# A change to a kernel

A Trainium2 kernel in raw Bass. Each change is traced through the code before it is run; then its result is given, and at the end why.

## The inputs

From the reference program:

~~~python
D_MODEL = 1024
BATCH = 1
SEQ = 256
DEPTH = 2
HEAD_DIM = 64
D_MIX = D_MODEL
SSM_WIDTH = D_MIX // 4
SSM_CH = 16
SSM_GROUPS = SSM_WIDTH // SSM_CH
SSM_STATE = 64
ATTN_HEADS = (D_MIX - SSM_WIDTH) // (2 * HEAD_DIM)
MLA_HEADS = ATTN_HEADS
MLA_NOPE = HEAD_DIM
MLA_ROPE = HEAD_DIM // 2
MLA_V = HEAD_DIM
MLA_Q_RANK = 192
MLA_KV_RANK = 128
NSA_HEADS = ATTN_HEADS
NSA_KV_HEADS = 2
NSA_REP = NSA_HEADS // NSA_KV_HEADS
NSA_DIM = HEAD_DIM
CMP_BLOCK = 32
CMP_STRIDE = 16
SEL_BLOCK = 64
SEL_TOPN = 8
WINDOW = 256
REL_BUCKETS = 32
REL_MAX_DIST = 128
XATTN_HEADS = 4
XATTN_DIM = D_MODEL // XATTN_HEADS
MEM_TOKENS = 256
FF_DENSE = 2816
N_EXPERTS = 8
TOP_K = 2
FF_EXPERT = 3584
Q_BLOCK = 128
ROPE_THETA = 10000.0
EPS = 1e-6
NEG_INF = -1e30
FORCE = 1e9
N_DENSE = (DEPTH + 1) // 2
N_MOE = DEPTH // 2
MLA_WIDTH = MLA_HEADS * MLA_V
NSA_WIDTH = NSA_HEADS * NSA_DIM
IN_COLS = sum(IN_SPLITS)
kernel_name = "hymba_s5_mla_nsa_moe_trunk"
~~~

The reference program's inputs, by name, type and shape:

~~~text
x: float32 [1, 256, 1024]
mem: float32 [1, 256, 1024]
w_in: float32 [2, 1024, 1778]
w_out: float32 [2, 1024, 1024]
mix_norm: float32 [2, 1024]
out_norm: float32 [2, 1024]
ssm_a_re: float32 [2, 16, 64]
ssm_a_im: float32 [2, 16, 64]
ssm_b_re: float32 [2, 16, 64, 16]
ssm_b_im: float32 [2, 16, 64, 16]
ssm_c_re: float32 [2, 16, 16, 64]
ssm_c_im: float32 [2, 16, 16, 64]
ssm_d: float32 [2, 256]
ssm_log_dt: float32 [2, 16]
ssm_w_glu: float32 [2, 256, 256]
mla_q_norm: float32 [2, 192]
mla_w_uq: float32 [2, 192, 576]
mla_kv_norm: float32 [2, 128]
mla_w_ukv: float32 [2, 128, 768]
nsa_cmp_pe: float32 [2, 2, 32, 64]
nsa_cmp_w1: float32 [2, 2, 2048, 64]
nsa_cmp_w2: float32 [2, 2, 64, 64]
rel_bias: float32 [32, 6]
xattn_norm: float32 [2, 1024]
mem_norm: float32 [2, 1024]
xattn_wq: float32 [2, 1024, 1024]
xattn_wkv: float32 [2, 1024, 2048]
xattn_wo: float32 [2, 1024, 1024]
ffn_norm: float32 [2, 1024]
dense_w_gate: float32 [1, 1024, 2816]
dense_w_up: float32 [1, 1024, 2816]
dense_w_down: float32 [1, 2816, 1024]
moe_router: float32 [1, 1024, 8]
moe_w_gate: float32 [1, 8, 1024, 3584]
moe_w_up: float32 [1, 8, 1024, 3584]
moe_w_down: float32 [1, 8, 3584, 1024]
final_norm: float32 [1024]
~~~

## The kernel

This version passes the check below. Parts that the changes do not touch are left out, as marked.

~~~python
import math
from contextlib import ExitStack
import concourse.bass as bass
from concourse import mybir
import numpy as np
ALU = mybir.AluOpType
ACT = mybir.ActivationFunctionType
AX = mybir.AxisListType
F32 = mybir.dt.float32
F32R = mybir.dt.float32r
U32 = mybir.dt.uint32
I32 = mybir.dt.int32
P = 128
D = 1024
KD = D // P
T = 256
TT = T // P
L = 2
NH = 6
# ... lines 20 to 26 left out
FD, FE = 2816, 3584
NE = 8
PIECE = 256
DENSE_PIECES, MOE_PIECES = FD // PIECE, FE // PIECE
# ... lines 31 to 33 left out
RING = 6
SLOT = 2048
COMMON = 27
DENSE_CHUNKS = 3 * DENSE_PIECES
MOE_CHUNKS = 3 * MOE_PIECES
LAYER_CHUNKS = COMMON + DENSE_CHUNKS
# ... lines 40 to 44 left out
for _n, _w in (("cols", 101), ("glu", 2 * 256), ("uq", 2 * 576), ("ukv", 768), ("w1", 2 * NPAIR * 64), ("w2", 2 * 64),
               ("bt", 2048), ("ct", 2 * 8 * 32)):
# ... lines 47 to 49 left out
C_MIX, C_OUT, C_XN, C_MEM, C_FFN = 0, 8, 16, 24, 32
# ... lines 51 to 54 left out
for _n, _w in (("ident", 128), ("cmask", 256), ("rope", 64), ("before", 128), ("ones", 128), ("iota", 256), ("iota8", 8),
               ("okc", 2), ("vcm", 6), ("half", 4), ("router", 64), ("dump", 4)):
    CS[_n] = (_at, _w)
    _at += _w
# ... lines 59 to 71 stand in the diff
               ("qn1", "act"), ("qr1", "dve"), ("bu1", "dve"), ("kn0", "act"), ("kn1", "act"), ("kn2", "act"), ("vm0", "act"),
# ... lines 73 to 77 left out
MEM_FIRST, MEM_VALUES = 7, 11
MEMK = {2: 0, 6: 1, 10: 2, 14: 3}
STATES = {1: 3, 3: 4, 5: 5, 7: 6, 9: 7}
STATES_OUT = {0: 2, 4: 3, 6: 4, 8: 5, 11: 6, 13: 7}
for _i in range(LEAD):
    _job(f"s{_i}", "dve")
for _i in range(HEADS):
    if _i + LEAD < HEADS:
        _job(f"s{_i + LEAD}", "dve")
    if _i in MEMK:
        _job(f"mk{MEMK[_i]}", "act", 7 + MEMK[_i])
    if _i in STATES:
# ... lines 90 to 95 left out
for _i in range(2):
# ... lines 97 to 99 left out
for _i in range(2, 4):
    _job(f"yT{_i}", "dve")
for _i in range(2):
# ... lines 103 to 106 left out
for _i in range(XH):
# ... lines 108 to 112 left out
for _i in range(XH):
# ... lines 114 to 116 left out
for _i in range(2):
# ... lines 118 to 138 left out
def trunk(nc, x, mem, weights, lparams, consts, onehot, relb, fgain, out, scratch, biasline, routed, expert_out, mem_cols):
    with ExitStack() as ctx:
        place = {}
        def sb(name, shape, dt=F32):
            place[name] = (nc.sbuf_base + 31) // 32 * 32
            return ctx.enter_context(nc.sbuf_tensor(name, shape, dt))
        def over(name, shape, of, at=0):
            return nc.alloc_sbuf_tensor_at(name, shape, F32R, offset=place[of] + 4 * at)
        def sem(name):
            return ctx.enter_context(nc.semaphore(name))
        ring = sb("ring", [P, RING, SLOT])
        attn = sb("attn", [P, 3 * SLOT])
        h = sb("h", [P, TT, D])
        row = sb("row", [P, TT, D])
        col = sb("col", [P, KD, T])
        memraw = sb("memraw", [P, KD, T])
# ... lines 155 to 157 left out
        big = sb("big", [P, 2, 8, T])
# ... lines 159 to 164 left out
        uT = sb("uT", [P, 2, T])
        qz = attn[:, 2 * NH * T:3 * NH * T].rearrange("p (h n) -> p h n", h=NH)
        kslT = sb("kslT", [P, T])
        kwnT = sb("kwnT", [P, T])
        vs = sb("vs", [P, TT, T])
        kc = attn[:, 3 * NH * T:4 * NH * T].rearrange("p (a b n) -> p a b n", a=2, b=3)
        pt = sb("pt", [P, 2, 512])
        xk = sb("xk", [P, KD, T])
        xv = sb("xv", [P, TT, D])
        small = sb("small", [P, 512])
# ... lines 175 to 177 left out
        kwr = sb("kwr", [P, TT, P])
        pcs = sb("pcs", [96, T])
        hid = sb("hid", [HD, 2, 32])
        hidr = sb("hidr", [HD, 96])
        vbd = sb("vbd", [96, 384])
# ... lines 183 to 188 stand in the diff
        coll = over("coll", [P, KD, T], "xk")
        xeu = [over("xeu0", [P, KD, P], "xk"), over("xeu1", [P, KD, P], "col")]
        xel = [over("xel0", [P, KD, P], "g"), over("xel1", [P, KD, P], "col", KD * P)]
# ... lines 192 to 197 stand in the diff
        to_slot = sb("to_slot", [P, 4], U32)
        from_slot = sb("from_slot", [P, 4], U32)
# ... lines 200 to 206 left out
        ident = cs("ident")
# ... lines 208 to 211 left out
        cols = lpv("cols")
# ... lines 213 to 219 left out
        rowf = row[:, :, :].rearrange("p t n -> p (t n)")
        z = rowf[:, 0:704].rearrange("p (t n) -> p t n", t=2)
# ... lines 222 to 228 stand in the diff
        coluf = colu[:, :, :].rearrange("p k n -> p (k n)")
        kTf = attn[:, NH * T:2 * NH * T]
# ... lines 231 to 233 left out
        biasrow = vm[0:NH, 0, :]
# ... lines 235 to 243 left out
        xkf = xk[:, :, :].rearrange("p k n -> p (k n)")
# ... lines 245 to 247 left out
        ss = small[:, 0:8]
        rstd = small[:, 8:16]
        gates = small[:, 16:52].rearrange("p (t n) -> p t n", t=2)
# ... lines 251 to 260 left out
        ssh = small[:, 436:440]
        top = small[:, 448:464].rearrange("p (t e) -> p t e", t=2)
# ... lines 263 to 268 stand in the diff
        landed = [sem(f"landed{i}") for i in range(RING)]
        weights_used = sem("weights_used")
        mem_landed = sem("mem_landed")
        x_landed = sem("x_landed")
        cst_landed = sem("cst_landed")
        bias_landed = sem("bias_landed")
        cols_landed = sem("cols_landed")
        lp_landed = sem("lp_landed")
        next_lp_landed = sem("next_lp_landed")
        s_scr = sem("s_scr")
# ... lines 279 to 284 stand in the diff
            return [sem(f"{name}_{l}") for l in range(L)]
        mm_done = lsem("mm_done")
        act_drained = lsem("act_drained")
        dve_drained = lsem("dve_drained")
        act_seq = sem("act_seq")
        dve_seq = sem("dve_seq")
        pool_seq = sem("pool_seq")
        pe_note = lsem("pe_note")
        ss_ready = lsem("ss_ready")
        rstd_ready = lsem("rstd_ready")
        z_ready = lsem("z_ready")
        scan_ready = lsem("scan_ready")
        ar1 = sem("ar1")
        wt_upper = lsem("wt_upper")
# ... lines 299 to 304 stand in the diff
        par_ready = lsem("par_ready")
        trig_ready = lsem("trig_ready")
        ftab_ready = lsem("ftab_ready")
        ct_ready = lsem("ct_ready")
        state_ready = lsem("state_ready")
        g_free = lsem("g_free")
        hid_ready = lsem("hid_ready")
        cmp_ready = lsem("cmp_ready")
# ... lines 313 to 321 left out
        split_done = sem("split_done")
        units_upper = sem("units_upper")
        silu_done = sem("silu_done")
        hid_done = sem("hid_done")
        hT_tr = sem("hT_tr")
        hT_done = sem("hT_done")
        ffn_added = sem("ffn_added")
# ... lines 329 to 331 left out
        moe_sems = {n: sem(f"moe_{n}") for n in MOE_COUNTS}
        moe = [ExpertPass(moe_sems, i) for i in range(2)]
        flag_again = sem("flag_again")
        final_ready = sem("final_ready")
        p_dve, p_act, p_pool, p_pe = sem("p_dve"), sem("p_act"), sem("p_pool"), sem("p_pe")
        f_dve, f_act, f_pool = sem("f_dve"), sem("f_act"), sem("f_pool")
        fg_landed = sem("fg_landed")
        zeroed = sem("zeroed")
# ... lines 340 to 346 stand in the diff
                return
            old, by, _ = JOBS[n]
            eng.wait_ge(act_drained[l] if by == "act" else dve_drained[l], DRAINS[by].index(old) + 1)
        def wait_tile(eng, l, name):
            c = JOBS[index(name)][2]
            if c is None:
                eng.wait_ge(mm_done[l], PLAIN.index(name) + 1)
            else:
                eng.wait_ge(weights_used, l * LAYER_CHUNKS + RING + c + 1)
# ... lines 356 to 360 left out
        def f32(ap):
            return ap.bitcast(F32)
        def split_product(pe, to, x_up, x_lo, w_up, w_lo, start, stop):
            pe.matmul(to, x_up, w_up, start=start, stop=False, skip_group_check=True)
            pe.matmul(to, x_up, w_lo, start=False, stop=False, skip_group_check=True)
            return pe.matmul(to, x_lo, w_up, start=False, stop=stop, skip_group_check=True)
# ... lines 367 to 380 left out
        def layer_chunk_lower(dve, l, c):
            dve.wait_ge(wt_upper[l], c + 1)
            dve.tensor_tensor(lower[:, c % RING, :], ring[:, c % RING, :], f32(upper_slot(c)), ALU.subtract).then_inc(wt_split[l], 1)
        hr = bigf[:, 0:1024].rearrange("p (b t n) -> p b t n", b=2, t=TT)
        gs = bigf[:, 2048:3072].rearrange("p (b t n) -> p b t n", b=2, t=TT)
        def third(q):
            return (q + 2) % 3
# ... lines 388 to 397 left out
        def dense_pe(pe, last_rows, last_columns):
            f0 = COMMON
            def part(i, half, n):
# ... lines 401 to 417 left out
                ins.then_inc(weights_used, 1)
            def turn(i, n):
                pe.wait_ge(hid_done, TT * n + TT)
                for f in range(2):
                    for t in range(TT):
# ... lines 423 to 431 stand in the diff
                    for t in range(TT):
                        x = slice(f * T + t * P, f * T + (t + 1) * P)
# ... lines 434 to 440 stand in the diff
                turn(i, n)
# ... lines 442 to 448 left out
            with pe.Fori(1, (DENSE_PIECES - 1) // 2) as r:
                step(0, 2 * r)
# ... lines 451 to 458 stand in the diff
        rank = bigf[:, 3120:3136].rearrange("p (t e) -> p t e", t=TT)
        oh1 = bigf[:, 3136:3152].rearrange("p (t e) -> p t e", t=TT)
# ... lines 461 to 466 left out
        before = cs("before")
        ones = cs("ones")
# ... lines 469 to 498 left out
        def moe_pe(pe, m, used, first):
# ... lines 500 to 515 left out
            def down(i, g, start=False, stop=False, final=False):
                up, lo = operands(3 * i + 2 if final else 3 * i + 4, 3 * g + (3 if final else 5))
                pe.wait_ge(m["ht"], m.at("ht", g + 1))
                for f in range(2):
                    x = slice(f * P, (f + 1) * P)
                    for nn in range(2):
                        w = slice(f * 1024 + nn * 512, f * 1024 + (nn + 1) * 512)
                        ins = split_product(pe, banks[3 + nn][:, :], htu[:, i % 2, x], htl[:, i % 2, x], up[:, w], lo[:, w],
# ... lines 524 to 530 stand in the diff
                        ins = pe.matmul(banks[5 + k // 4][:, (k % 4) * P:(k % 4 + 1) * P], row[:, t, k * P:(k + 1) * P], oh[:, t, :],
# ... lines 532 to 723 left out
        def dense_dve(dve, last_half, next_angles):
# ... lines 725 to 756 left out
            step(1, 2 * e + 1, e)
# ... lines 758 to 768 stand in the diff
            n = [0]
            def link(ins):
                n[0] += 1
                ins.then_inc(ar1, 1)
                dve.wait_ge(ar1, n[0])
# ... lines 774 to 897 left out
        def moe_pool(pool, m, tile):
            places = cs("iota")[:, tile * P:(tile + 1) * P]
            n = [0]
            def link(ins):
                n[0] += 1
                ins.then_inc(m["index"], 1)
                pool.wait_ge(m["index"], m.at("index", n[0]))
# ... lines 905 to 911 stand in the diff
            pool.tensor_tensor(choice[:, :, 1, :], sel, oh1, ALU.subtract)
# ... lines 913 to 991 left out
        def _(pe):
# ... lines 993 to 995 left out
            def turn_blocks(stage, src, tiles, t):
                for i in tiles:
                    if t == 0:
                        wait_free(pe, l, f"{stage}T{i}")
                    b = bank(f"{stage}T{i}")
                    for k in range(2):
                        f = (2 * i + k) * P
                        ins = pe.transpose(b[:, (k * TT + t) * P:(k * TT + t + 1) * P], src[:, t, f:f + P], ident)
                    if t == TT - 1:
                        finish(f"{stage}T{i}", ins)
            def transpose_rows(stage, src=row, tiles=range(4)):
                for i in tiles:
                    for t in range(TT):
                        turn_blocks(stage, src, (i,), t)
# ... lines 1010 to 1012 left out
            def features_out(name, c, x_up, x_lo, stage=None):
                up, lo = split_chunk(c)
                wait_free(pe, l, name)
                for m in range(2):
                    for k in range(KD):
                        if stage and m == 0 and k % 2 == 0:
                            wait_drained(pe, l, f"{stage}T{k // 2}")
                        w = slice(k * 256 + m * P, k * 256 + (m + 1) * P)
                        ins = split_product(pe, bank(name)[:, m * T:(m + 1) * T], up[:, w], lo[:, w],
                                            x_up[:, k, :], x_lo[:, k, :], k == 0, k == KD - 1)
                finish(name, ins)
            def half_features_out(name, c, m, x_up, x_lo):
                up, lo = split_chunk(c)
                wait_free(pe, l, name)
                for k in range(KD):
                    w = slice(k * 256 + m * P, k * 256 + (m + 1) * P)
                    ins = split_product(pe, bank(name)[:, 0:T], up[:, w], lo[:, w], x_up[:, k, :], x_lo[:, k, :],
                                        k == 0, k == KD - 1)
                finish(name, ins)
            def narrow_tokens_out(name, c, x_up, x_lo):
                up, lo = split_chunk(c)
                wait_free(pe, l, name)
                for t in range(TT):
                    for k in range(KD):
                        x, w = slice(t * P, (t + 1) * P), slice(k * 256, (k + 1) * 256)
                        ins = split_product(pe, bank(name)[:, t * 256:(t + 1) * 256], x_up[:, k, x], x_lo[:, k, x],
                                            up[:, w], lo[:, w], k == 0, k == KD - 1)
                finish(name, ins)
            def tokens_out(stage, c0, x_up, x_lo, parts=range(2)):
                for part in parts:
                    up, lo = split_chunk(c0 + part)
                    for t in range(TT):
# ... lines 1045 to 1052 left out
                            finish(name, ins)
# ... lines 1054 to 1089 stand in the diff
                    for c in range(2):
                        ins = mm(bank(name)[:, c * T:(c + 1) * T], bt[:, j, c, :], uT[:, j // 4, :], start=True, stop=True)
                    finish(name, ins)
                def state_outputs(j):
# ... lines 1094 to 1096 left out
                    mm(y, cp[:, 1, j, :], state[j % 4][:, 1, :], start=False, stop=True).then_inc(g_free[l], 1)
# ... lines 1098 to 1235 left out
                for i in range(HEADS):
                    if i + LEAD < HEADS:
                        scores(i + LEAD)
# ... lines 1239 to 1245 stand in the diff
                    wait_free(pe, l, f"pT{i}")
# ... lines 1247 to 1260 left out
                for t in range(TT):
                    for k in range(2):
                        ins = mm(bank("gl")[:, t * T:(t + 1) * T], uT[:, k, t * P:(t + 1) * P], glu[:, k, :],
# ... lines 1264 to 1274 stand in the diff
                wait_drained(pe, l, "yT3")
                tokens_out("wo0", 15, colr, xor, (1,))
# ... lines 1277 to 1322 left out
                def last_rows():
                    wait_drained(pe, l, "xw1_1")
                    transpose_rows("f", h, (2, 3))
                def last_columns():
                    pe.wait_ge(act_drained[l], len(DRAINS["act"]))
# ... lines 1328 to 1334 stand in the diff
                    moe_pe(pe, moe[0], weights_used, MOE_FIRST)
# ... lines 1336 to 1342 left out
        def _(act):
            A = act.activation
            seq = [0]
            def link(ins):
                seq[0] += 1
                ins.then_inc(act_seq, 1)
# ... lines 1349 to 1357 stand in the diff
                    for k in range(2):
                        kk = 2 * i + k
                        ins = A(to[:, kk, :], bank(f"{stage}T{i}")[:, k * T:(k + 1) * T], ACT.Copy,
                                scale=cols[:, gain + kk:gain + kk + 1])
                    ins.then_inc(tr_upper[l], 1)
            def step_lengths(l):
                A(par[:, 0, :], cols[:, C_LDT:C_LDT + 8], ACT.Exp).then_inc(trig_ready[l], 1)
            def trigonometry(l):
                act.wait_ge(par_ready[l], 1)
                A(par[:, 6, :], par[:, 1, :], ACT.Exp).then_inc(trig_ready[l], 1)
                A(par[:, 7, :], par[:, 4, :], ACT.Sin).then_inc(trig_ready[l], 1)
                A(par[:, 8, :], par[:, 5, :], ACT.Sin).then_inc(trig_ready[l], 1)
            def memory_scale():
                act.wait_ge(p_pool, 1)
                for t in range(TT):
                    A(memrows[:, t, :], memrows[:, t, :], ACT.Copy, scale=rstd[:, 6 + t:7 + t]).then_inc(p_act, 1)
            def memory_drain(i):
                act.wait_ge(p_pe, 1 + (2 if i == 0 else 4))
                A(memraw[:, 2 * i:2 * i + 2, :], banks[5 + i % 3][:, :], ACT.Copy).then_inc(p_act, 1)
            act.dma_start(lp[:, 0:LP["cols"][1]], lparams[0][:, 0:LP["cols"][1]]).then_inc(cols_landed, 16)
            act.dma_start(pt[0:33, 0, :], onehot).then_inc(bias_landed, 16)
# ... lines 1379 to 1414 stand in the diff
                if l == 0:
                    memory_drain(0)
                layer_chunk_upper(act, l, 6)
# ... lines 1418 to 1429 stand in the diff
                A(z[:, 0, 192:320], z[:, 0, 192:320], ACT.Copy, scale=rstd[:, 4:5])
                A(z[:, 1, 192:320], z[:, 1, 192:320], ACT.Copy, scale=rstd[:, 5:6]).then_inc(z_ready[l], 1)
                wait_tile(act, l, "vs")
# ... lines 1433 to 1447 stand in the diff
                wait_drained(act, l, "hid")
# ... lines 1449 to 1573 left out
        def _(dve):
            seq = [0]
            def link(ins):
                seq[0] += 1
                ins.then_inc(dve_seq, 1)
                dve.wait_ge(dve_seq, seq[0])
            def drained(ins):
                ins.then_inc(dve_drained[l], 1)
            def settled(name):
                dve.wait_ge(dve_drained[l], DRAINS["dve"].index(name) + 1)
            def tt(out, a, b, op):
                return dve.tensor_tensor(out, a, b, op)
            def squares(src, junk, to):
                return dve.tensor_tensor_reduce(junk, src, src, 1.0, 0.0, ALU.mult, ALU.add, to)
            def mean_eps(a, n, width):
                return dve.tensor_scalar(ss[:, a:a + n], ss[:, a:a + n], 1.0 / width, EPS, ALU.mult, ALU.add)
            def transposes_lower(stage, to, gain, n, tiles=range(4), up=colr):
                for i in tiles:
                    dve.wait_ge(tr_upper[l], n + i + 1)
                    for k in range(2):
                        kk = 2 * i + k
                        ins = dve.scalar_tensor_tensor(to[:, kk, :], bank(f"{stage}T{i}")[:, k * T:(k + 1) * T],
# ... lines 1596 to 1613 stand in the diff
            q = [par[:, i, :] for i in range(16)]
# ... lines 1615 to 1633 left out
            angles(0)
# ... lines 1635 to 1655 stand in the diff
                    mean_eps(6, 2, D).then_inc(p_dve, 1)
                layer_chunk_lower(dve, l, 2)
# ... lines 1658 to 1697 left out
                dve.memset(qz[64:128, 0:3, :], 0.0)
# ... lines 1699 to 1719 stand in the diff
                t1 = pt[:, 1, 0:256].rearrange("p (j n) -> p j n", j=8)
# ... lines 1721 to 1723 left out
                link(tt(t1, ct[:, 1], frb, ALU.mult))
# ... lines 1725 to 1737 stand in the diff
                    tt(tmpd[:, 0:2, :], b, f0, ALU.mult)
                    drained(tt(tmpd[:, 2:4, :], b, f1, ALU.mult))
# ... lines 1740 to 1746 left out
                dve.wait_ge(mem_back if l else mem_kept, 16)
# ... lines 1748 to 1754 stand in the diff
                    ins = dve.tensor_copy(rt[0:64, 0, v:v + 1], b[0:64, v * 45 + 30:v * 45 + 31])
# ... lines 1756 to 1760 left out
                drained(ins)
# ... lines 1762 to 1986 left out
        def _(pool):
            seq = [0]
            def link(ins):
                seq[0] += 1
                ins.then_inc(pool_seq, 1)
                pool.wait_ge(pool_seq, seq[0])
            def tt(out, a, b, op):
                return pool.tensor_tensor(out, a, b, op)
# ... lines 1995 to 1998 left out
            def tables(l, re, im, other):
                table.update(re=re, im=im, other=other)
                pool.wait_ge(trig_ready[l], 4)
                pool.tensor_copy(re[:, :, 0:1], par[:, 8, :].unsqueeze(2))
                link(pool.tensor_copy(im[:, :, 0:1], par[:, 7, :].unsqueeze(2)))
            def double(m):
# ... lines 2005 to 2011 left out
                link(tt(y, im[:, :, 0:m], a, ALU.mult))
# ... lines 2013 to 2023 stand in the diff
                    pool.wait_ge(s_scr, 16)
                    pool.dma_start(scratch[:, :, :], biasline.unsqueeze(1).broadcast_to([NH, P, 384])).then_inc(bias_spread, 16)
                    link(double(64))
                pool.wait_ge(ss_ready[l], 2)
# ... lines 2028 to 2034 stand in the diff
                    pool.dma_start(btab[:, :, :], skew).then_inc(bias_back, 16)
# ... lines 2036 to 2042 stand in the diff
                    link(tt(gg[:, 1, :], tmpp[:, 1, :], tmpp[:, 2, :], ALU.add))
                    pool.sem_inc(state_ready[l], 1)
                pool.wait_ge(ss_ready[l], 3)
                power(0, 6, rstd_ready[l])
                pool.wait_ge(ss_ready[l], 4)
                power(0, 2, rstd_ready[l])
                pool.wait_ge(ss_ready[l], 5)
# ... lines 2050 to 2133 left out
        def down(e, i):
            put(blocks(experts[e][2][i * PIECE:(i + 1) * PIECE]))
        flat = [(e, i) for e in range(len(experts)) for i in range(pieces)]
        gu(*flat[0])
        for now, after in zip(flat, flat[1:]):
# ... lines 2139 to 2207 left out
    for gi in range(16):
# ... lines 2209 to 2241 left out
~~~

## The check

Each version is built for the chip and then run in the instruction-level simulator with its race detector on. The run must end, and the outputs must be finite and agree with the reference within bounds. A version can fail by a data race, a semaphore race, a deadlock, NaN or inf, wrong values, a read of memory that it has not written, or a refusal by the build. The simulator fills memory that was never written with NaN and refuses most reads of bytes that still belong to an earlier tile.

## Change 1, to the kernel above

~~~diff
--- before.py
+++ after.py
@@ -59,13 +59,14 @@
 CSW = _at
 ROT = 5
 JOBS = []
+COLUMN_BANKS = {"hT0": 5, "hT1": 6, "hT2": 7, "hT3": 4}
 def _job(name, eng, chunk=None):
     JOBS.append((name, eng, chunk))
 for _i in range(4):
     _job(f"hT{_i}", "dve")
-for _i, (_n, _e) in enumerate((("u", "act"), ("zA", "act"), ("zB", "act"), ("q0", "dve"), ("q1", "dve"))):
+for _i, (_n, _e) in enumerate((("u", "dve"), ("zA", "act"), ("zB", "act"), ("q0", "dve"), ("q1", "dve"))):
     _job(_n, _e, _i)
-_job("ck", "act")
+_job("ck", "dve")
 _job("cv", "dve", 5)
 _job("vs", "dve", 6)
 for _n, _e in (("cqT", "act"), ("ckvT", "act"), ("kwT", "act"), ("hid", "dve"), ("bu0", "dve"), ("qn0", "act"), ("qr0", "dve"),
@@ -183,6 +184,7 @@
         xc = sb("xc", [P, TT, NH, 16])
         pc = sb("pc", [P, TT, NH, 16])
         eight = sb("eight", [P, 16])
+        rows_bc = sb("rows_bc", [P, T])
         upper = over("upper", [P, 3, SLOT], "attn")
         lower = over("lower", [P, RING, SLOT], "ring")
         colu = over("colu", [P, KD, T], "xv")
@@ -192,6 +194,7 @@
         htu = over("htu", [P, 2, 512], "big", 1024)
         htl = over("htl", [P, 2, 512], "pt")
         colr = over("colr", [P, KD, T], "col")
+        bigr = over("bigr", [P, KD, T], "big")
         memr = over("memr", [P, KD, T], "memraw")
         xor = over("xor", [P, KD, T], "big", KD * T)
         idx = sb("idx", [P, 8], U32)
@@ -222,7 +225,8 @@
         krp = rowf[:, 704:896].rearrange("p (t n) -> p t n", t=2)
         qrow = rowf[:, 896:2048].rearrange("p (t h n) -> p t h n", t=2, h=NH)
         prob = kc[:, :, :, :].rearrange("p a b n -> p (a b n)")[:, 0:1536].rearrange("p (b n) -> p b n", b=4)
-        ftab = big
+        ftab = [[big[:, 0], big[:, 1]], [col, big[:, 1]]]
+        columns = [colr, bigr]
         bigf = big[:, :, :, :].rearrange("p a b n -> p (a b n)")
         state = [g[:, 0], g[:, 1]] + [lpv("uq")[:, i * 512:(i + 1) * 512].rearrange("p (c n) -> p c n", c=2) for i in range(2)]
         colf = col[:, :, :].rearrange("p k n -> p (k n)")
@@ -263,6 +267,7 @@
         tied = small[:, 464:480]
         keep = small[:, 480:496]
         xsc = small[:, 440:442]
+        rstd_half = small[:, 496:498]
         banks = [ctx.enter_context(nc.psum_tensor(f"bank{i}", [P, 512], F32)) for i in range(8)]
         ob = [banks[5], banks[6]]
         yb = banks[7]
@@ -279,6 +284,7 @@
         s_out = sem("s_out")
         bias_spread = sem("bias_spread")
         bias_back = sem("bias_back")
+        rows_read = sem("rows_read")
         mem_kept = sem("mem_kept")
         mem_back = sem("mem_back")
         def lsem(name):
@@ -299,6 +305,10 @@
         wt_split = lsem("wt_split")
         tr_upper = lsem("tr_upper")
         row_ready = lsem("row_ready")
+        squared = lsem("squared")
+        diagonal_ready = lsem("diagonal_ready")
+        rows_spread = lsem("rows_spread")
+        dense_done = sem("dense_done")
         mem_upper = lsem("mem_upper")
         mem_split = lsem("mem_split")
         rope_ready = lsem("rope_ready")
@@ -340,7 +350,9 @@
         def index(name):
             return NAMES.index(name)
         def bank(name):
-            return banks[index(name) % ROT]
+            if name in COLUMN_BANKS:
+                return banks[COLUMN_BANKS[name]]
+            return banks[(index(name) - len(COLUMN_BANKS)) % ROT]
         def wait_free(eng, l, name):
             n = index(name) - ROT
             if n < 0:
@@ -423,9 +435,9 @@
                         c = f * T + t * P
                         ins = pe.transpose(banks[7][:, c:c + P], hr[:, i % 2, t, f * P:(f + 1) * P], ident)
                 ins.then_inc(hT_tr, 1)
-            def down(i, n, start=False, last=False):
-                q = f0 + (3 * i + 2 if last else 3 * i + 4)
-                pe.wait_ge(split_done, 3 * n + (3 if last else 5))
+            def down(i, n, start=False):
+                q = f0 + 3 * i + 4
+                pe.wait_ge(split_done, 3 * n + 5)
                 pe.wait_ge(hT_done, n + 1)
                 up, lo = upper[:, third(q), :], lower[:, q % RING, :]
                 for f in range(2):
@@ -434,7 +446,7 @@
                         for nn in range(2):
                             w = slice(f * 1024 + nn * 512, f * 1024 + (nn + 1) * 512)
                             ins = split_product(pe, banks[2 * t + nn][:, :], htu[:, i % 2, x], htl[:, i % 2, x],
-                                                up[:, w], lo[:, w], start and f == 0, last and f == 1)
+                                                up[:, w], lo[:, w], start and f == 0, False)
                 ins.then_inc(weights_used, 1)
             def step(i, n, start=False):
                 part(i + 1, 0, n + 1)
@@ -451,8 +463,20 @@
                 step(1, 2 * r + 1)
             n = DENSE_PIECES - 1
             turn(n, n)
-            down(n, n, last=True)
-            pe.wait_ge(weights_used, RING + LAYER_CHUNKS)
+            def last_down():
+                q = f0 + 3 * n + 2
+                pe.wait_ge(split_done, 3 * n + 3)
+                pe.wait_ge(hT_done, n + 1)
+                up, lo = upper[:, third(q), :], lower[:, q % RING, :]
+                for nn in range(2):
+                    for t in range(TT):
+                        for f in range(2):
+                            x = slice(f * T + t * P, f * T + (t + 1) * P)
+                            w = slice(f * 1024 + nn * 512, f * 1024 + (nn + 1) * 512)
+                            ins = split_product(pe, banks[2 * t + nn][:, :], htu[:, n % 2, x], htl[:, n % 2, x],
+                                                up[:, w], lo[:, w], False, f == 1)
+                        ins.then_inc(weights_used if (nn, t) == (1, TT - 1) else dense_done, 1)
+            return last_down
         lg = bigf[:, 3072:3088].rearrange("p (t e) -> p t e", t=TT)
         sel = bigf[:, 3088:3104].rearrange("p (t e) -> p t e", t=TT)
         comb = bigf[:, 3104:3120].rearrange("p (t e) -> p t e", t=TT)
@@ -524,7 +548,7 @@
                                             start and f == 0, stop and f == 1)
                 ins.then_inc(used, 1)
             def gather_first():
-                pe.wait_ge(row_ready[1], 6)
+                pe.wait_ge(row_ready[1], 4)
                 pe.wait_ge(m["onehot"], m.at("onehot", 1))
                 for k in range(KD):
                     for t in range(TT):
@@ -758,11 +782,13 @@
             step(DENSE_PIECES - 3, DENSE_PIECES - 3)
             step(DENSE_PIECES - 2, DENSE_PIECES - 2, chunks=1)
             units(DENSE_PIECES - 1, DENSE_PIECES - 1)
-            for c in range(2):
-                layer_chunk_lower(dve, 1, c)
-            dve.wait_ge(weights_used, RING + LAYER_CHUNKS)
-            for t in range(TT):
-                for n in range(2):
+            layer_chunk_lower(dve, 1, 0)
+            for n in range(2):
+                for t in range(TT):
+                    if (n, t) == (1, TT - 1):
+                        dve.wait_ge(weights_used, RING + LAYER_CHUNKS)
+                    else:
+                        dve.wait_ge(dense_done, 2 * n + t + 1)
                     hs = h[:, t, n * 512:(n + 1) * 512]
                     dve.tensor_tensor(hs, hs, banks[2 * t + n][:, :], ALU.add).then_inc(ffn_added, 1)
         def router_on_dve(dve):
@@ -905,7 +931,7 @@
             def load(e):
                 pool.dma_start(xr[:, e % 2, :], routed[e * P:(e + 1) * P, :]).then_inc(m[f"rows{e % 2}"], 16)
             pool.sem_inc(m["ye_free"], 1)
-            pool.wait_ge(row_ready[1], 6)
+            pool.wait_ge(row_ready[1], 4)
             pool.wait_ge(m["onehot"], m.at("onehot", 1))
             pool.tensor_scalar(over8, rank, float(P) - 0.5, None, ALU.is_lt if tile else ALU.is_ge)
             pool.tensor_copy(choice[:, :, 0, :], oh1)
@@ -1054,36 +1080,48 @@
                         elif t == TT - 1:
                             ins.then_inc(weights_used, 1)
             pe.sem_inc(weights_used, RING)
-            pe.wait_ge(p_dve, 1)
-            mm(banks[7][0:NH, 0:384], pt[0:33, 1, 0:NH], pt[0:33, 0, 0:384], start=True, stop=True).then_inc(p_pe, 1)
             pe.wait_ge(cst_landed, 16)
             def turn_memory(i):
                 if i == 0:
-                    pe.wait_ge(p_dve, 2)
+                    pe.wait_ge(rows_read, 1)
+                    pe.wait_ge(p_act, 2)
+                if i == 3:
                     pe.wait_ge(p_act, 3)
-                if i == 3:
-                    pe.wait_ge(p_act, 4)
                 for k in range(2):
                     for t in range(TT):
                         f = (2 * i + k) * P
                         ins = pe.transpose(banks[5 + i % 3][:, (k * TT + t) * P:(k * TT + t + 1) * P], memrows[:, t, f:f + P], ident)
                 ins.then_inc(p_pe, 1)
             for l in range(L):
-                pe.wait_ge(row_ready[l], 2)
-                transpose_rows("h")
-                features_out("u", 0, colr, coll, "h")
-                narrow_tokens_out("zA", 1, colr, coll)
-                narrow_tokens_out("zB", 2, colr, coll)
-                features_out("q0", 3, colr, coll)
+                xh = columns[l]
+                if l == 0:
+                    pe.wait_ge(x_landed, 16)
+                    transpose_rows("h", h)
+                    pe.wait_ge(p_dve, 1)
+                    mm(banks[3][0:NH, 0:384], pt[0:33, 1, 0:NH], pt[0:33, 0, 0:384], start=True, stop=True).then_inc(p_pe, 1)
+                else:
+                    last_down()
+                    for n in range(2):
+                        for t in range(TT):
+                            pe.wait_ge(ffn_added, 2 * n + t + 1)
+                            turn_blocks("h", h, (2 * n, 2 * n + 1), t)
+                features_out("u", 0, xh, coll, "h")
+                pe.wait_ge(diagonal_ready[l], 1)
+                for t in range(TT):
+                    ins = mm(banks[5][:, t * P:(t + 1) * P], ones, pt[:, 0, t * P:(t + 1) * P], start=True, stop=True)
+                ins.then_inc(rows_spread[l], 1)
+                narrow_tokens_out("zA", 1, xh, coll)
+                narrow_tokens_out("zB", 2, xh, coll)
+                features_out("q0", 3, xh, coll)
                 if l == 0:
                     for i in range(3):
                         turn_memory(i)
-                features_out("q1", 4, colr, coll)
+                features_out("q1", 4, xh, coll)
                 if l == 0:
                     turn_memory(3)
                 for v, name in enumerate(("ck", "cv")):
-                    half_features_out(name, 5, v, colr, coll)
-                narrow_tokens_out("vs", 6, colr, coll)
+                    half_features_out(name, 5, v, xh, coll)
+                narrow_tokens_out("vs", 6, xh, coll)
                 def state_inputs(j):
                     name = f"bu{j}"
                     wait_free(pe, l, name)
@@ -1239,7 +1277,7 @@
                     if i in MEMK:
                         if MEMK[i] == 0:
                             pe.wait_ge(mem_split[l], KD)
-                        features_out(f"mk{MEMK[i]}", MEM_FIRST + MEMK[i], colr, memr)
+                        features_out(f"mk{MEMK[i]}", MEM_FIRST + MEMK[i], xh, memr)
                     if i in STATES:
                         state_inputs(STATES[i])
                     pe.wait_ge(prob_ready[l], i + 1)
@@ -1264,11 +1302,11 @@
                                  start=(k == 0), stop=(k == 1))
                 finish("gl", ins)
                 outputs(HEADS - 1)
-                tokens_out("mv0", MEM_VALUES, colr, memr)
-                tokens_out("mv1", MEM_VALUES + 2, colr, memr, (0,))
-                pe.wait_ge(row_ready[l], 4)
+                tokens_out("mv0", MEM_VALUES, xh, memr)
+                tokens_out("mv1", MEM_VALUES + 2, xh, memr, (0,))
+                pe.wait_ge(row_ready[l], 2)
                 transpose_rows("y", row, (0, 1))
-                tokens_out("mv1", MEM_VALUES + 2, colr, memr, (1,))
+                tokens_out("mv1", MEM_VALUES + 2, xh, memr, (1,))
                 transpose_rows("y", row, (2, 3))
                 wait_drained(pe, l, "yT1")
                 tokens_out("wo0", 15, colr, xor, (0,))
@@ -1328,7 +1366,7 @@
                     pe.wait_ge(dve_drained[l], len(DRAINS["dve"]))
                 if l == 0:
                     wait_drained(pe, l, "fT1")
-                    dense_pe(pe, last_rows, last_columns)
+                    last_down = dense_pe(pe, last_rows, last_columns)
                 else:
                     wait_drained(pe, l, "fT1")
                     route_on_pe(pe, last_rows, last_columns)
@@ -1349,9 +1387,6 @@
                 act.wait_ge(act_seq, seq[0])
             def drained(ins):
                 ins.then_inc(act_drained[l], 1)
-            def scale_rows(n):
-                act.wait_ge(rstd_ready[l], n)
-                A(row[:, 0, :], h[:, 0, :], ACT.Copy, scale=rstd[:, 0:1]).then_inc(row_ready[l], 1)
             def transposes_upper(l, stage, gain, tiles=range(4), to=colr):
                 for i in tiles:
                     wait_tile(act, l, f"{stage}T{i}")
@@ -1379,36 +1414,44 @@
             act.dma_start(pt[0:33, 1, 0:NH], relb).then_inc(bias_landed, 16)
             act.wait_ge(cols_landed, 16)
             step_lengths(0)
-            act.wait_ge(x_landed, 16)
-            for t in range(TT):
-                ins = A(xkf[:, t * D:(t + 1) * D], h[:, t, :], ACT.Square, accum_out=ss[:, t:t + 1])
-            ins.then_inc(p_act, 1)
-            trigonometry(0)
+            def row_squares():
+                for t in range(TT):
+                    ins = A(row[:, t, :], h[:, t, :], ACT.Square, accum_out=ss[:, t:t + 1])
+                ins.then_inc(squared[l], 1)
             for l in range(L):
+                xh = columns[l]
                 if l:
-                    act.wait_ge(weights_used, RING + LAYER_CHUNKS)
+                    act.wait_ge(hid_done, TT * DENSE_PIECES)
                     act.wait_ge(ftab_ready[l], 1)
                     A(bigf[:, 2048:4096], rowf, ACT.Copy).then_inc(ftab_ready[l], 1)
-                    A(bigf[:, 0:2048], colf, ACT.Copy).then_inc(ftab_ready[l], 1)
-                    act.wait_ge(ftab_ready[l], 3)
-                    scale_rows(1)
+                    transposes_upper(l, "h", C_MIX, to=xh)
+                    act.wait_ge(ftab_ready[l], 2)
+                    act.wait_ge(ffn_added, 4)
+                    row_squares()
                 else:
+                    transposes_upper(l, "h", C_MIX, (0, 1))
                     layer_chunk_upper(act, 0, 0)
-                transposes_upper(l, "h", C_MIX)
-                if l == 0:
+                    transposes_upper(l, "h", C_MIX, (2, 3))
+                    trigonometry(0)
                     layer_chunk_upper(act, 0, 1)
+                    row_squares()
                 wait_tile(act, l, "u")
                 layer_chunk_upper(act, l, 2)
-                drained(A(uT[:, :, :], bank("u")[:, :], ACT.Copy))
                 wait_tile(act, l, "zA")
                 layer_chunk_upper(act, l, 3)
-                drained(A(z[:, :, 0:256], bank("zA")[:, :].rearrange("p (t n) -> p t n", t=2), ACT.Copy))
+                act.wait_ge(diagonal_ready[l], 1)
+                b = bank("zA")[:, :].rearrange("p (t n) -> p t n", t=2)
+                for t in range(TT):
+                    ins = A(z[:, t, 0:256], b[:, t, :], ACT.Copy, scale=rstd[:, t:t + 1])
+                drained(ins)
                 wait_tile(act, l, "zB")
                 layer_chunk_upper(act, l, 4)
                 b = bank("zB")[:, :].rearrange("p (t n) -> p t n", t=2)
-                A(z[:, :, 256:352], b[:, :, 0:96], ACT.Copy)
-                A(gates, b[:, :, 96:114], ACT.Tanh, scale=0.5)
-                drained(A(kwr[:, :, :], b[:, :, 114:242], ACT.Copy))
+                for t in range(TT):
+                    A(z[:, t, 256:352], b[:, t, 0:96], ACT.Copy, scale=rstd[:, t:t + 1])
+                    A(gates[:, t, :], b[:, t, 96:114], ACT.Tanh, scale=rstd_half[:, t:t + 1])
+                    ins = A(kwr[:, t, :], b[:, t, 114:242], ACT.Copy, scale=rstd[:, t:t + 1])
+                drained(ins)
                 if l == 0:
                     memory_scale()
                 layer_chunk_upper(act, l, 5)
@@ -1418,12 +1461,6 @@
                 if l == 0:
                     for i in range(1, 4):
                         memory_drain(i)
-                wait_tile(act, l, "ck")
-                for gi in range(2):
-                    b = bank("ck")[gi * 64:(gi + 1) * 64, 0:T]
-                    A(kc[0:64, 0, gi, :], b, ACT.Copy)
-                    ins = A(kc[64:128, 0, gi, 0:255], b[:, 1:256], ACT.Copy)
-                drained(ins)
                 act.wait_ge(rstd_ready[l], 2)
                 for t in range(TT):
                     A(z[:, t, 0:192], z[:, t, 0:192], ACT.Copy, scale=rstd[:, 2 + t:3 + t])
@@ -1433,15 +1470,15 @@
                 if l:
                     act.wait_ge(mem_back, 16)
                 else:
-                    act.wait_ge(p_act, 7)
+                    act.wait_ge(p_act, 6)
                 for k in range(KD):
-                    A(colr[:, k, :], memraw[:, k, :], ACT.Copy, scale=cols[:, C_MEM + k:C_MEM + k + 1]).then_inc(mem_upper[l], 1)
+                    A(xh[:, k, :], memraw[:, k, :], ACT.Copy, scale=cols[:, C_MEM + k:C_MEM + k + 1]).then_inc(mem_upper[l], 1)
                 wait_tile(act, l, "cqT")
                 A(ql[:, 0, :], bank("cqT")[:, 0:256], ACT.Copy, scale=cols[:, C_QN:C_QN + 1])
                 drained(A(ql[0:64, 1, :], bank("cqT")[0:64, 256:512], ACT.Copy, scale=cols[0:64, C_QN + 1:C_QN + 2]))
                 wait_tile(act, l, "ckvT")
                 A(ckvT[:, :], bank("ckvT")[:, 0:256], ACT.Copy, scale=cols[:, C_KVN:C_KVN + 1])
-                act.wait_ge(ftab_ready[l], 2 * l + 1)
+                act.wait_ge(ftab_ready[l], l + 1)
                 drained(A(kT[64:96, :, :], bank("ckvT")[64:96, 256:512].unsqueeze(1).broadcast_to([32, NH, T]), ACT.Copy))
                 wait_tile(act, l, "kwT")
                 drained(A(kwnT[:, :], bank("kwT")[:, 0:256], ACT.Copy))
@@ -1596,18 +1633,6 @@
                                                        cols[:, gain + kk:gain + kk + 1], f32(up[:, kk, :]),
                                                        ALU.mult, ALU.subtract)
                     drained(ins)
-            def norm_h(junk, l):
-                for t in range(TT):
-                    if l:
-                        dve.wait_ge(ffn_added, 2 * t + 2)
-                    ins = squares(h[:, t, :], junk[:, t * D:(t + 1) * D], ss[:, t:t + 1])
-                link(ins)
-                mean_eps(0, 2, D).then_inc(ss_ready[l], 1)
-            def scale_rows(n):
-                dve.wait_ge(rstd_ready[l], n)
-                if l:
-                    dve.wait_ge(ftab_ready[l], 3)
-                dve.tensor_scalar(row[:, 1, :], h[:, 1, :], rstd[:, 1:2], None, ALU.mult).then_inc(row_ready[l], 1)
             for ap, v in ((ql[64:128, 1, :], 0.0), (hid[:, :, :], 0.0), (pc[:, :, :, :], 0.0),
                           (xc[:, :, :, :], NEG)):
                 dve.memset(ap, v)
@@ -1635,21 +1660,34 @@
             dve.wait_ge(bias_landed, 32)
             dve.tensor_scalar(pt[0:33, 1, 0:NH], pt[0:33, 1, 0:NH], 8.0, None, ALU.mult).then_inc(p_dve, 1)
             for l in range(L):
+                xh = columns[l]
                 if l:
-                    norm_h(xkf, l)
-                    scale_rows(1)
+                    transposes_lower("h", coll, C_MIX, 0, up=xh)
                 else:
-                    dve.wait_ge(p_act, 1)
-                    mean_eps(0, 2, D).then_inc(ss_ready[l], 1)
-                    dve.wait_ge(rstd_ready[l], 1)
-                    for t in range(TT):
-                        dve.tensor_scalar(row[:, t, :], h[:, t, :], rstd[:, t:t + 1], None, ALU.mult).then_inc(row_ready[l], 1)
+                    transposes_lower("h", coll, C_MIX, 0, (0, 1))
+                    layer_chunk_lower(dve, l, 0)
+                    transposes_lower("h", coll, C_MIX, 0, (2, 3))
                     dve.wait_ge(p_pe, 1)
-                    dve.tensor_copy(biasrow, banks[7][0:NH, 0:384]).then_inc(p_dve, 1)
-                    layer_chunk_lower(dve, l, 0)
-                transposes_lower("h", coll, C_MIX, 0)
+                    dve.tensor_copy(biasrow, banks[3][0:NH, 0:384]).then_inc(p_dve, 1)
+                layer_chunk_lower(dve, l, 1)
+                dve.wait_ge(squared[l], 1)
+                mean_eps(0, 2, D).then_inc(ss_ready[l], 1)
+                dve.wait_ge(rstd_ready[l], 1)
+                dve.tensor_scalar(rstd_half, rstd[:, 0:2], 0.5, None, ALU.mult)
+                for t in range(TT):
+                    ins = dve.tensor_scalar(pt[:, 0, t * P:(t + 1) * P], ident, rstd[:, t:t + 1], None, ALU.mult)
+                ins.then_inc(diagonal_ready[l], 1)
+                dve.wait_ge(rows_spread[l], 1)
+                spread = dve.tensor_copy(rows_bc[:, :], banks[5][:, 0:T])
                 if l == 0:
-                    layer_chunk_lower(dve, l, 1)
+                    spread.then_inc(rows_read, 1)
+                    dve.wait_ge(rows_read, 1)
+                else:
+                    link(spread)
+                wait_tile(dve, l, "u")
+                drained(tt(uT[:, :, :], bank("u")[:, :].rearrange("p (c n) -> p c n", c=2),
+                           rows_bc[:, :].unsqueeze(1).broadcast_to([P, 2, T]), ALU.mult))
+                if l == 0:
                     dve.wait_ge(mem_landed, 16)
                     for t in range(TT):
                         link(squares(memrows[:, t, :], btabf[:, 0:D], ss[:, 6 + t:7 + t]))
@@ -1699,21 +1737,24 @@
                 dve.memset(qz[0:64, 3:6, :], 0.0)
                 wait_tile(dve, l, "q0")
                 b = bank("q0")[:, :].rearrange("p (m n) -> p m n", m=2)
-                dve.tensor_copy(qz[0:64, 0:2, :], b[0:64])
-                drained(dve.tensor_copy(qz[64:128, 3:5, :], b[64:128]))
+                r = rows_bc[:, :].unsqueeze(1).broadcast_to([P, 2, T])
+                tt(qz[0:64, 0:2, :], b[0:64], r[0:64], ALU.mult)
+                drained(tt(qz[64:128, 3:5, :], b[64:128], r[64:128], ALU.mult))
                 layer_chunk_lower(dve, l, 6)
                 rotate((krp[:, :, 64:80], krp[:, :, 80:96]), z[:, :, 320:336], z[:, :, 336:352], cos2, sin2,
                        [P, 2, 16]).then_inc(rope_ready[l], 1)
                 wait_tile(dve, l, "q1")
-                dve.tensor_copy(qz[0:64, 2, :], bank("q1")[0:64, 0:256])
-                dve.tensor_copy(qz[64:128, 5, :], bank("q1")[64:128, 0:256])
-                drained(dve.tensor_copy(kslT[:, :], bank("q1")[:, 256:512]))
-                wait_tile(dve, l, "cv")
-                for gi in range(2):
-                    b = bank("cv")[gi * 64:(gi + 1) * 64, 0:T]
-                    dve.tensor_copy(kc[0:64, 1, gi, :], b)
-                    ins = dve.tensor_copy(kc[64:128, 1, gi, 0:255], b[:, 1:256])
-                drained(ins)
+                tt(qz[0:64, 2, :], bank("q1")[0:64, 0:256], rows_bc[0:64, :], ALU.mult)
+                tt(qz[64:128, 5, :], bank("q1")[64:128, 0:256], rows_bc[64:128, :], ALU.mult)
+                drained(tt(kslT[:, :], bank("q1")[:, 256:512], rows_bc[:, :], ALU.mult))
+                for v, name in enumerate(("ck", "cv")):
+                    wait_tile(dve, l, name)
+                    for gi in range(2):
+                        x = slice(gi * 64, (gi + 1) * 64)
+                        b = bank(name)[x, 0:T]
+                        tt(kc[0:64, v, gi, :], b, rows_bc[x, :], ALU.mult)
+                        ins = tt(kc[64:128, v, gi, 0:255], b[:, 1:256], rows_bc[x, 1:256], ALU.mult)
+                    drained(ins)
                 dve.wait_ge(lp_landed, 16)
                 frb, fib = (f.unsqueeze(2).broadcast_to([P, 8, 32]) for f in (fr, fi))
                 t0 = pt[:, 0, 0:256].rearrange("p (j n) -> p j n", j=8)
@@ -1725,13 +1766,15 @@
                 tt(cp[:, 0], cp[:, 0], t0, ALU.subtract)
                 dve.scalar_tensor_tensor(cp[:, 1], cp[:, 1], -1.0, t1, ALU.mult, ALU.subtract).then_inc(ct_ready[l], 1)
                 wait_tile(dve, l, "vs")
-                drained(dve.tensor_copy(vs[:, :, :], bank("vs")[:, :].rearrange("p (t n) -> p t n", t=2)))
+                for t in range(TT):
+                    ins = dve.tensor_scalar(vs[:, t, :], bank("vs")[:, t * 256:(t + 1) * 256], rstd[:, t:t + 1], None, ALU.mult)
+                drained(ins)
                 def states(j):
                     wait_tile(dve, l, f"bu{j}")
                     if j == 0:
-                        dve.wait_ge(ftab_ready[l], 2 * l + 1)
+                        dve.wait_ge(ftab_ready[l], l + 1)
                     b = bank(f"bu{j}")[:, :].rearrange("p (c n) -> p c n", c=2)
-                    f0, f1 = (ftab[:, c, j, :].unsqueeze(1).broadcast_to([P, 2, T]) for c in range(2))
+                    f0, f1 = (ftab[l][c][:, j, :].unsqueeze(1).broadcast_to([P, 2, T]) for c in range(2))
                     if j >= 4:
                         dve.wait_ge(g_free[l], j - 3)
                     gg = state[j % 4]
@@ -1748,7 +1791,7 @@
                 for k in range(KD):
                     dve.wait_ge(mem_upper[l], k + 1)
                     dve.scalar_tensor_tensor(memr[:, k, :], memraw[:, k, :], cols[:, C_MEM + k:C_MEM + k + 1],
-                                             f32(colr[:, k, :]), ALU.mult, ALU.subtract).then_inc(mem_split[l], 1)
+                                             f32(xh[:, k, :]), ALU.mult, ALU.subtract).then_inc(mem_split[l], 1)
                 wait_tile(dve, l, "hid")
                 b = bank("hid")
                 for v in range(2):
@@ -2013,11 +2056,14 @@
                 tt(re[:, :, m:2 * m], re[:, :, m:2 * m], x, ALU.subtract)
                 return tt(im[:, :, m:2 * m], im[:, :, m:2 * m], y, ALU.add)
             for l in range(L):
+                if l == 0:
+                    tables(0, *ftab[0], kTf[:, 512:])
+                    for m in (1, 2, 4, 8):
+                        link(double(m))
                 pool.wait_ge(ss_ready[l], 1)
                 power(0, 2, rstd_ready[l])
                 if l == 0:
-                    tables(0, ftab[:, 0], ftab[:, 1], kTf[:, 512:])
-                    for m in (1, 2, 4, 8, 16, 32):
+                    for m in (16, 32):
                         link(double(m))
                     pool.wait_ge(p_dve, 3)
                     power(6, 2, p_pool)
@@ -2028,7 +2074,7 @@
                 power(2, 4, rstd_ready[l])
                 if l == 0:
                     double(128).then_inc(ftab_ready[l], 1)
-                    pool.wait_ge(p_act, 7)
+                    pool.wait_ge(p_act, 6)
                     pool.dma_start(mem_cols, memrawf).then_inc(mem_kept, 16)
                     pool.wait_ge(bias_spread, 16)
                     skew = bass.AP(scratch.tensor, 127, [[383, P], [P * 384, NH], [1, T]])
@@ -2036,7 +2082,7 @@
                 for j in range(8):
                     pool.wait_ge(scan_ready[l], j + 1)
                     gg = state[j % 4]
-                    f0, f1 = (ftab[:, c, j, :].unsqueeze(1).broadcast_to([P, 2, T]) for c in range(2))
+                    f0, f1 = (ftab[l][c][:, j, :].unsqueeze(1).broadcast_to([P, 2, T]) for c in range(2))
                     tt(tmpp[:, 0:2, :], gg, f0, ALU.mult)
                     link(tt(tmpp[:, 2:4, :], gg, f1, ALU.mult))
                     tt(gg[:, 0, :], tmpp[:, 0, :], tmpp[:, 3, :], ALU.subtract)
~~~

### Trace

1. Hunks in order.
- COLUMN_BANKS puts hT0..hT3 in banks 5, 6, 7, 4; "u" and "ck" become "dve" jobs.
- New `rows_bc` [P,256] (1 KiB), `bigr` over big[:,0], `ftab` per layer, `columns`, `rstd_half` = small[:,496:498].
- New semaphores rows_read, squared, diagonal_ready, rows_spread, dense_done.
- `bank()` becomes (index-4)%5.
- Dense: the last down product moves to `last_down`, with n outermost; the dense_dve additions follow that order, and chunk 1's split moves out.
- row_ready waits drop 6 to 4 and 4 to 2.
- PE: raw h is transposed, bias product moves to bank 3, a ones × diagonal product goes to bank 5, xh replaces colr.
- ACT, DVE, Pool: row scaling is removed and rstd is applied on drains; p_act and ftab_ready counts change; four doublings move earlier.

2. Banks. Indices: u 4, zA 5, zB 6, q0 7, q1 8, ck 9, cv 10, vs 11. Banks: u 0, zA 1, zB 2, q0 3, q1 4, ck 0. `wait_free` uses index-5: q1 waits hT3, which held bank 4; ck waits u, bank 0. zA, zB and q0 wait hT0..hT2, harmless. Is bank 3 free of the bias product before q0? DVE copies `banks[3][0:NH, 0:384]` before it issues diagonal_ready, and PE passes `pe.wait_ge(diagonal_ready[l], 1)` before zA. VectorE is a strict FIFO by the Trainium skill's TensorE page, so the copy is behind the wait. Closed.

3. Bank 5. hT0 is drained because `features_out("u", ..., "h")` waits for all four hT drains. The two start=True products use columns 0:128 and 128:256 of one bank. The Trainium skill's PSUM page says a first matmul clears bits, not data, and neither half accumulates afterwards, so both survive. Next user at l=0 is turn_memory(0), which waits rows_read 1, the increment on the copy out. At l=1 the next users are later attention outputs, behind DVE drains of q0 and later that follow the copy.

4. The diagonal: `pt[:, 0, ...] = ident * rstd[token]`; ones^T × diagonal gives rstd[n] on every partition. At l=0 pt[0:33,0] held onehot; DVE waits p_pe 1 first. At l=1 pt is htl, read by last_down; DVE has passed hT tiles that PE issued after last_down, and MATMULs complete in program order. Later t0 writes pt[:,0] after rows_spread. rows_bc is read only after rows_read or `link(spread)`, so the same-engine read-after-write has its wait.

5. Startup at l=0. PE waits cst_landed and x_landed before the h transposes. ACT lost its x_landed wait: are row_squares safe? They follow the ACT waits for hT tiles, hence x_landed through PE. ident on DVE is covered likewise. ACT order: tiles 0,1, chunk 0, tiles 2,3, trigonometry, chunk 1, squares. DVE: tiles 0,1, chunk 0, tiles 2,3, bias copy, chunk 1, squared. Pool needs trig_ready 4 (1 from step_lengths, 3 from trigonometry), issued before the squares, then ss_ready 1. No cycle.

6. p_act counts: memory_scale gives 1, 2, drain 0 gives 3, drains 1..3 give 6. turn_memory waits 2 and, for i=3, 3; both `wait_ge(p_act, 6)` match. p_dve: relb 1, bias row 2, mean_eps 3, unchanged. p_pe: bias 1, turns 2..5; drain waits 3 and 5, unchanged.
PE's zB needs chunk 2's split, after the memory squares on DVE; these need only mem_landed, so zB does not wait on itself. row_ready loses two increments per layer; the printed waits lose two each.

7. Dense end, 11 pieces. last_down has q = 27+30+2 = 59, split_done 33, hT_done 11. Pairs in order (0,0) bank 0, (0,1) bank 2, (1,0) bank 1, (1,1) bank 3. dense_done becomes 1, 2, 3 and weights_used reaches RING+60 on the fourth. DVE waits dense_done 1, 2, 3 and then RING+LAYER_CHUNKS, the same order, raising ffn_added 1..4. PE waits ffn_added 2n+t+1, then transposes h[:,t] tiles 2n, 2n+1, columns 512n..512n+511: exactly the half added. Tiles finish hT0, hT1, hT2, hT3. u in bank 0 starts after ffn_added 4. DVE's chunk 0 split precedes the additions and chunk 1 follows the hT lowers, so wt_split keeps its order.

8. Banks 4..7 at l=1 start: `turn_blocks` has no wait_free for indices 0..3. last_down waited hT_done 11 and `turn` waited hid_done 22, so the gate/up and bank 7 drains are behind. Closed.

9. big at l=1. ACT waits hid_done 22 and overwrites 2048:4096, covering gs; gs was consumed in producing hid. Then bigr 0:2048 covers hr and htu (1024:2048). Could it overwrite htu while last_down reads? ACT waits the hT tiles, which PE issues after last_down. Closed. row is copied before row_squares overwrites it, with ftab_ready 2 waited. z is written after diagonal_ready, which followed squared.

10. ftab at l=1 is [col, big[:,1]]. Pool left the real part in col (formerly copied from colf); ACT copies rowf into big[:,1]. Consumers wait l+1: 1 at l=0, 2 at l=1, matching one Pool and one ACT increment. xh is now bigr, so the memory columns no longer overwrite col. Later y uppers write col after the states have fed y. Memory columns in big[:,0] live until mv1's second part, past the old table's life. Whether a line left out uses big[:,0] as scratch there is not printed.

11. Scaling. zA, zB, kwr and vs are token-major with rstd[:,t]; tanh uses scale 0.5·rstd, and rstd_half is written before diagonal_ready. u, q0, q1, ck, cv are feature-major with rows_bc; the shifted copy pairs `b[:, 1:256]` with `rows_bc[x, 1:256]`. Is rstd[:,0:2] alive at vs? Pool's power(0,6) follows ss_ready 3 and the scans; power(2,4) and power(6,2) touch other columns. It is alive.

12. Legality and drain order. Each DVE product with `rows_bc` has one PSUM and one SBUF input starting at the same partition, so the two-SBUF-input hang and the two-PSUM-input rule do not apply. DVE drains run hT, u, q0, q1, ck, cv, vs, as in JOBS. bu0 waits vs and hid waits cv, so uT and kc are complete. Eight semaphores are added; the core has 256, of which some are reserved, and the total is not printed. 1 KiB of growth is small.

13. Forecast: no fault stands in the printed lines. The riskiest new access is the write of bigr over htu, closed by `last_down()` preceding the h transposes on PE. The remaining doubt is unseen scratch use of big[:,0] or small[:,496:498]. A pass is expected.

Verdict before the run: it passes the check (chance of passing: 77 in 100).

### Result

The version passed the check. It also gave the right result on a Trainium2 chip.

## Why change 1 passed

A near version failed with a data race:

~~~text
RaceCondition: Single-core race (core 0)
WRITE(ring) without proper synchronization with prior op READ(lower_50) which is PE instruction #2232, but this WRITE is only synchronized with PE instructions through #2224. The current op is SDMA packets on HWDGE queue of SP (qSPDynamicHW) engines 0,1,2,3,4,5,6,7,8,9,10,11,12,13,14,15 (#70 on engine 0).
Prior Instruction I-2346 :  PE Matmult out=[dt.float32@bank2_set:[[512, 128], [1, 512]]] in=[dt.float32r@lower_50_set+10240:[[12288, 128], [1, 512]], dt.float32r@htu_57_set+128:[[1024, 128], [1, 128]]] start_tensor_calc=False stop_tensor_calc=False tile_size=(128, 128) tile_position=(0, 0) 
[cut]
~~~

From that version to this one:

~~~diff
--- before.py
+++ after.py
@@ -476,6 +476,5 @@
                             ins = split_product(pe, banks[2 * t + nn][:, :], htu[:, n % 2, x], htl[:, n % 2, x],
                                                 up[:, w], lo[:, w], False, f == 1)
-                        ins.then_inc(dense_done, 1)
-                pe.sem_inc(weights_used, 1)
+                        ins.then_inc(weights_used if (nn, t) == (1, TT - 1) else dense_done, 1)
             return last_down
         lg = bigf[:, 3072:3088].rearrange("p (t e) -> p t e", t=TT)
@@ -787,5 +786,8 @@
             for n in range(2):
                 for t in range(TT):
-                    dve.wait_ge(dense_done, 2 * n + t + 1)
+                    if (n, t) == (1, TT - 1):
+                        dve.wait_ge(weights_used, RING + LAYER_CHUNKS)
+                    else:
+                        dve.wait_ge(dense_done, 2 * n + t + 1)
                     hs = h[:, t, n * 512:(n + 1) * 512]
                     dve.tensor_tensor(hs, hs, banks[2 * t + n][:, :], ALU.add).then_inc(ffn_added, 1)
~~~

The place most easily broken is the end of `last_down`. The weights sit in `lower`, which `over("lower", [P, RING, SLOT], "ring")` lays over the ring that SP's DMAs refill, and `weights_used` is what releases a slot. In this version the last matmul itself carries the increment: `ins.then_inc(weights_used if (nn, t) == (1, TT - 1) else dense_done, 1)`. It fires when that matmul completes, and matmuls complete in program order, so every read of the slot is finished.

The near version put `pe.sem_inc(weights_used, 1)` after the loop. The Trainium skill's PSUM page states the rule: the sequencer waits only for earlier instructions to be dispatched, so an increment of its own is no completion signal. The message shows this: SP's write to `ring` was synchronized with PE only through #2224, while PE #2232, a matmul into bank2 reading `lower_50`, was still open. Bank2 is `banks[2 * t + nn]` with t = 1, nn = 0, the second of the four pairs. The `dense_done` increment of that pair sits on its last matmul and is waited for by DVE; it does not release the slot to SP.

Moving the fourth increment leaves `dense_done` at 3. DVE's last addition therefore waits `weights_used` at `RING + LAYER_CHUNKS`, which counts this chunk; a wait for `dense_done` 4 would never end.

The trace in hindsight. The forecast was right. Step 7 decided it: it counted `dense_done` 1, 2, 3, put the fourth increment on `weights_used`, and matched DVE's four waits. It did not say why that increment must ride on the matmul, nor name `lower` lying over `ring`, which is the risk the near run exposed; step 13 named bigr over htu as riskiest instead. Step 8 is loosely worded: `turn_blocks` does call `wait_free`, which returns at once for indices 0..3. Step 8 also rested partly on lines left out, step 9 on unseen consumers of gs. The pass settles step 10's doubt about scratch use of big[:,0], step 12's semaphore total and step 13's doubt about small[:,496:498], for this build and input; the chip run gave the right result too.

To carry over. When one completion increment is split over several matmuls, check that the semaphore which frees a DMA-refilled weight slot is still attached to the last matmul reading it or a later one, not to a separate `sem_inc` with no covering wait or drain before it, and that each waiter's count matches the new split.
